# A change to a kernel

A Trainium2 kernel in Tile for eight cores. Each change is traced through the code before it is run; then its result is given, and at the end why.

## The inputs

From the reference program:

~~~python
D_MODEL = 1024
BATCH = 1
SEQ = 256
DEPTH = 2
CTX_LEN = 256
GRID_W = 64
N_MIXERS = 2
N_HEADS = 8
HEAD_DIM = 64
V_DIM = 2 * HEAD_DIM
QK_WIDTH = N_HEADS * 2 * HEAD_DIM
V_WIDTH = N_HEADS * V_DIM
ROPE_THETA = 10000.0
ROPE_PAIRS = HEAD_DIM // 4
N_FOURIER_GROUPS = 4
FOURIER_GROUP = D_MODEL // N_FOURIER_GROUPS
D_FF = 2816
N_MOD = 9
Q_BLOCK = 128
EPS = 1e-6
N_ATTN_LAYERS = (DEPTH + N_MIXERS - 1) // N_MIXERS
N_FOURIER_LAYERS = DEPTH // N_MIXERS
kernel_name = "hybrid_diffattn_fnet_macaron_dit_block"
_drawn_inputs = setup_float32
def setup_float32(seed: int = 0) -> dict:
    key = jax.random.key(0)
    ks = jax.random.split(key, 24)
    nrm = jax.random.normal
    f32 = jnp.float32
    NA, NF = N_ATTN_LAYERS, N_FOURIER_LAYERS
    return {
        "x": nrm(ks[0], (BATCH, SEQ, D_MODEL), f32),
        "c": nrm(ks[1], (BATCH, D_MODEL), f32),
        "ctx": nrm(ks[2], (BATCH, CTX_LEN, D_MODEL), f32),
        "c_ctx": nrm(ks[3], (D_MODEL,), f32),
        "norm_g": 1.0 + 0.05 * nrm(ks[4], (DEPTH, 3, D_MODEL), f32),
        "w_mod": 0.5 * nrm(ks[5], (DEPTH, D_MODEL, N_MOD * D_MODEL), f32) * D_MODEL ** -0.5,
        "b_mod": 0.01 * nrm(ks[6], (DEPTH, N_MOD * D_MODEL), f32),
        "ffn1_w_gu": nrm(ks[7], (DEPTH, D_MODEL, 2 * D_FF), f32) * D_MODEL ** -0.5,
        "ffn1_w_d": nrm(ks[8], (DEPTH, D_FF, D_MODEL), f32) * D_FF ** -0.5,
        "ffn2_w_gu": nrm(ks[9], (DEPTH, D_MODEL, 2 * D_FF), f32) * D_MODEL ** -0.5,
        "ffn2_w_d": nrm(ks[10], (DEPTH, D_FF, D_MODEL), f32) * D_FF ** -0.5,
        "attn_w_qkv": nrm(ks[11], (NA, D_MODEL, 2 * QK_WIDTH + V_WIDTH), f32) * D_MODEL ** -0.5,
        "attn_w_o": nrm(ks[12], (NA, V_WIDTH, D_MODEL), f32) * V_WIDTH ** -0.5,
        "attn_q_g": 1.0 + 0.05 * nrm(ks[13], (NA, HEAD_DIM), f32),
        "attn_k_g": 1.0 + 0.05 * nrm(ks[14], (NA, HEAD_DIM), f32),
        "attn_lam_q1": 0.1 * nrm(ks[15], (NA, HEAD_DIM), f32),
        "attn_lam_k1": 0.1 * nrm(ks[16], (NA, HEAD_DIM), f32),
        "attn_lam_q2": 0.1 * nrm(ks[17], (NA, HEAD_DIM), f32),
        "attn_lam_k2": 0.1 * nrm(ks[18], (NA, HEAD_DIM), f32),
        "attn_sub_g": 1.0 + 0.05 * nrm(ks[19], (NA, V_DIM), f32),
        "fourier_w": nrm(ks[20], (NF, D_MODEL, D_MODEL), f32) * D_MODEL ** -0.5,
    }
def setup_float32(seed=0):
    import zlib
    import numpy as np
    out = dict(_drawn_inputs(seed))
    spreads = {}
    factors = {'norm_g': 2.694,
     'b_mod': 3.318,
     'attn_q_g': 8.0,
     'attn_k_g': 8.0,
     'attn_lam_q1': 6.559,
     'attn_lam_k1': 8.0,
     'attn_lam_q2': 6.974,
     'attn_lam_k2': 8.0,
     'attn_sub_g': 4.837}
    for name, (base, spread) in spreads.items():
        noise = np.random.default_rng([zlib.crc32(name.encode()), seed]).standard_normal(out[name].shape)
        drawn = base * np.exp(spread * noise) if base else spread * noise
        out[name] = __import__('jax').numpy.asarray(drawn.astype(out[name].dtype))
    for name, factor in factors.items():
        out[name] = (out[name] * factor).astype(out[name].dtype)
    return out
def setup_inputs():
    return {k: jnp.asarray(v).astype(jnp.bfloat16) for k, v in setup_float32(0).items()}
~~~

## The kernel

This version passes the check below. Parts that the changes do not touch are left out, as marked.

~~~python
import math
import numpy as np
import ml_dtypes
import concourse.bass as bass
from concourse import mybir
A8 = ("core_a", "core_b", "hbm")
ALU = mybir.AluOpType
AF = mybir.ActivationFunctionType
AX = mybir.AxisListType
F32, F16, BF, I32 = mybir.dt.float32, mybir.dt.float16, mybir.dt.bfloat16, mybir.dt.int32
GRP = [list(range(8))]
FF = 352
MT = ((0, 128), (128, 128), (256, 96))
def input_shard_spec():
    return {
        "c": (None, A8),
        "c_ctx": (A8,),
        "w_mod": (None, A8, None),
        "ffn1_w_d": (None, A8, None),
        "ffn2_w_d": (None, A8, None),
        "attn_w_o": (None, A8, None),
        "fourier_w": (None, None, A8),
    }
def _consts():
    n = np.arange(256)
    ang = 2 * np.pi * np.outer(n, n) / 256
    C = (np.cos(ang) / 16).reshape(2, 128, 256).transpose(1, 0, 2).reshape(128, 512)
    S = (np.sin(ang) / 16).reshape(2, 128, 256).transpose(1, 0, 2).reshape(128, 512)
# ... lines 29 to 37 left out
    cols = np.tile(np.arange(64, dtype=np.float32), 4)
# ... lines 39 to 42 left out
    st = np.zeros((128, 256), np.float32)
# ... lines 44 to 46 left out
        st[p] = sin[:, ax, i] * (-1.0 if hh == 0 else 1.0)
    kf = np.concatenate([ct, st], axis=1).astype(np.float32)
    return k16, kbf, kf
def kernel(tc, ins, outs):
    nc = tc.nc
    V, S, P, T, Y = nc.vector, nc.scalar, nc.gpsimd, nc.tensor, nc.sync
    ET = mybir.EngineType
    NOSYNC = mybir.DependencyInfo(mybir.DependencyClass.NoSync, mybir.DependencyReason.DATA)
    SYNC = mybir.DependencyInfo(mybir.DependencyClass.Sync, mybir.DependencyReason.DATA)
# ... lines 56 to 58 left out
    with tc.sbuf_pool(name="sb", bufs=1) as sb, tc.sbuf_pool(name="wk", bufs=2) as wk, tc.psum_pool(name="ps", bufs=1) as ps, tc.manual_schedule(engines={ET.PE, ET.Activation, ET.DVE, ET.SP, ET.Pool}):
        def bank(tag, bufs, dt=F32):
            return ps.tile([128, 512] if dt == F32 else [128, 1024], dt, tag=tag, bufs=bufs, name=tag)
        def gu_bank(dt=F32):
            return bank("gu", 3, dt)
        def dn_bank(dt=F32):
            return bank("dn", 3, dt)
        def sm_bank(dt=F32):
            return bank("sm", 2, dt)
        MW = {"m0": 32, "m1": 64, "m2": 24, "m3": 72}
# ... lines 69 to 72 left out
        def ld(out, in_, after=None):
            i = Y.dma_start(out=out, in_=in_)
            if paced[0]:
                tc.add_manual_dep(i.ins, loads[-paced[0]].ins.name, SYNC, reason="pace")
            if after is not None:
                tc.add_manual_dep(i.ins, after.ins.name, SYNC, reason="pace")
            loads.append(i)
            return i
        craw = sb.tile([128, 2], BF, name="craw")
        doh = nc.inline_tensor(np.repeat(np.eye(8, dtype=np.float32), 128, axis=0), name="doh")
        dsel = nc.inline_tensor(np.tile(np.eye(16), (8, 1)).astype(np.float16), name="dsel")
        wm0 = sb.tile([128, 9216], BF, tag="wm", name="wm0")
        k16 = sb.tile([128, 1792], F16, name="k16s")
        kbf = sb.tile([128, 512], BF, name="kbfs")
        kfl = sb.tile([128, 512], F32, name="kfls")
        id16, perm16 = k16[:, 0:128], k16[:, 128:256]
        idbf, blk64, on1024, on128 = kbf[:, 0:128], kbf[:, 128:256], kbf[:, 256:384], kbf[:, 384:512]
        xt = [wk.tile([128, 1024], BF, tag="rv", bufs=4, name=f"xt{g}") for g in range(4)]
        xo = sb.tile([64, 1024], BF, name="xo")
        bm = sb.tile([72, 2, 128], BF, name="bm")
        ng = sb.tile([48, 128], BF, name="ng")
        tok = [ins["ctx"][0][0:128, :], ins["ctx"][0][128:256, :], ins["x"][0][0:128, :], ins["x"][0][128:256, :]]
        wgu, wd = {}, {}
        def ld_gu(l, f, parts=1):
            w = sb.tile([128, 8, 2, FF], BF, name=f"wgu{l}{f}")
            wgu[l, f] = w
            n = 8 // parts
            out = []
            for j in range(2):
                src = ins[f"ffn{f}_w_gu"][l][:, bass.ds(pid * FF + j * 2816, FF)].rearrange("(k p) f -> p k f", p=128)
                for q in range(parts):
                    out.append(lambda o=w[:, q * n:(q + 1) * n, j, :], s=src[:, q * n:(q + 1) * n, :], **kw: ld(o, s, **kw))
            return out
        def ld_d(l, f, **kw):
            w = sb.tile([128, 3, 1024], BF, name=f"wd{l}{f}")
            ld(w[:, 0:2, :], ins[f"ffn{f}_w_d"][l][0:256, :].rearrange("(k p) f -> p k f", p=128), **kw)
            ld(w[0:96, 2, :], ins[f"ffn{f}_w_d"][l][256:352, :])
            wd[l, f] = w
        S.dma_start(out=craw[:, 0:1], in_=ins["c"][0].rearrange("(p o) -> p o", o=1))
        S.dma_start(out=craw[:, 1:2], in_=ins["c_ctx"].rearrange("(p o) -> p o", o=1))
# ... lines 113 to 121 left out
        eps = sb.tile([128, 1], F32, name="eps")
        V.memset(eps[:], 1e-6)
        mhalf = sb.tile([128, 1], F32, name="mhalf")
        V.memset(mhalf[:], -0.5)
        epsr = sb.tile([1, 128], F32, name="epsr")
        V.memset(epsr[:], 1e-6)
        ones1 = sb.tile([1, 128], F32, name="ones1")
        V.memset(ones1[:], 1.0)
        wz = sb.tile([128, 128], F16, name="wz")
        V.memset(wz[:], 0.0)
        def warm(n, tile=None):
            tile = sm_bank() if tile is None else tile
            for _ in range(n):
                T.matmul(tile[:, 0:128], lhsT=wz[:], rhs=wz[:], start=True, stop=True)
        def rsqrt(out, v, w, name):
            t = wk.tile([128, w], F32, tag=f"rs_t{w}", name=name + "t")
            u = wk.tile([128, w], F32, tag=f"rs_u{w}", name=name + "u")
# ... lines 139 to 150 left out
            V.scalar_tensor_tensor(out, u[:], 1.5, out, ALU.add, ALU.mult)
        def run(*gens):
            gens = list(gens)
            while gens:
                for g in list(gens):
                    if next(g, StopIteration) is StopIteration:
                        gens.remove(g)
        def late(g, n):
            for _ in range(n):
                yield
            yield from g
        opened = []
        def out_tile(kind):
            c = kind[0]
            if c == "p":
                return wk.tile([128, 8, 128], F16, tag="rv", bufs=4, name="rv")
            if c == "h":
                return wk.tile([128, 8, 8, 16], F16, tag="hall", bufs=4, name="hall")
            if c == "m":
                return sb.tile([128, 8, MW[kind]], F32, name="mr" + kind)
            if c == "s":
                return wk.tile([128, 1], F32, tag="rft", name="rft")
            if c == "q":
                return wk.tile([128, 1024], F16, tag="rv", bufs=4, name="rq")
            if c == "f":
                return sb.tile([128, 8, 2, 16], F16, name="fr")
            return wk.tile([128, 1024], BF, tag="xr", name="oall")
        def view(kind, t):
            if kind[0] == "h":
                return t[:].rearrange("p r a t -> p r (a t)")
            if kind[0] == "f":
                return t[:].rearrange("p a h t -> p a (h t)")
            return t[:]
        def open_next():
            if not order or opened:
                return
            kind = order.pop(0)
            t = out_tile(kind)
            o = view(kind, t)
            cm = tc.collective(replica_groups=GRP, shared_outs=[o], sems=1, stream=kind)
            opened.append((kind, t, o, cm, cm.__enter__()))
        def exchange(kind, in_):
            print("ORD", kind, flush=True)
            order.append(kind)
            open_next()
            k2, t, o, cm, cc = opened.pop()
            assert k2 == kind, (k2, kind)
            c = kind[0]
            pat = dict(rearrange="R p S f -> S p R f") if c in "pf" else dict(rearrange="R (S t) f -> S (R t) f") if c == "q" else dict(repeat="R p f -> S (R p) f" if c in "os" else "R p f -> S p R f")
            inc = cc.remote_dma_broadcast_einops(o, in_, remote_sem=cc.sems[0], **pat)
            cc.wait_inc(cc.sems[0], inc, acquire=[o])
            cm.__exit__(None, None, None)
            open_next()
            return t
        wms = [wm0]
        cs = sb.tile([128, 2], F16, name="cs")
        S.activation(cs[:], craw[:], AF.Silu)
        cop = {}
        cz = sb.tile([128, 32], F16, name="cz")
        P.memset(cz[:], 0.0)
        S.copy(cz[:, 0:1], cs[:, 0:1])
        def mods_partial(l, b0, b1, nv, name, stream):
            n = b1 - b0
            pm = sm_bank()
            for b in range(b0, b1):
                T.matmul(pm[:, (b - b0) * nv:(b - b0 + 1) * nv], lhsT=wms[l][:, b * 128:(b + 1) * 128], rhs=cs[:, 0:nv], start=True, stop=True)
            mine = sb.tile([128, n * nv], F32, name=name + "p")
            cop[name] = V.tensor_copy(mine[:], pm[:, 0:n * nv])
            return exchange(stream, mine[:])
        def mods_tail(l, n, n1):
            pm = gu_bank()
            mine = sb.tile([128, n], F32, name="m1p")
            for b in range(n):
                T.matmul(pm[:, b:b + 32], lhsT=wms[l][:, b * 128:(b + 1) * 128], rhs=cz[:], start=True, stop=True)
                if b == n1:
                    yield
            yield
            V.tensor_copy(mine[:], pm[:, 0:n])
            yield exchange("m3", mine[:])
        bt = sb.tile([128, 2, 72], F32, name="bt")
        gt = sb.tile([128, 2, 3, 8], F32, name="gt")
        md = {(0, 0): sb.tile([128, 9, 8], F32, name="md00"), (0, 1): sb.tile([128, 9, 8], F32, name="md01"), (1, 0): sb.tile([128, 9, 8], F32, name="md10")}
        md16 = {}
        coef = {}
        def mods_finish(l, every, b0, b1, nv):
            n = b1 - b0
            tot = sb.tile([128, n * nv], F32, name=f"mt{l}{b0}")
            last["tot"] = V.tensor_reduce(tot[:], every[:].rearrange("p r f -> p f r"), AX.X, ALU.add)
            for v in reversed(range(nv)):
                V.tensor_tensor(md[l, v][:].rearrange("p k a -> p (k a)")[:, b0:b1], tot[:].rearrange("p (n v) -> p n v", v=nv)[:, :, v], bt[:, l, b0:b1], ALU.add)
        def mod_ab(l, v, j):
            a = sb.tile([128, 8], F32, name=f"ca{l}{v}{j}")
            V.scalar_tensor_tensor(a[:], md[l, v][:, 3 * j + 1, :], 1.0, gt[:, l, j, :], ALU.add, ALU.mult)
            coef[l, v, j] = (a, md[l, v][:, 3 * j, :])
        def mod_b16(l, j, vs):
            W = 32 if len(vs) == 1 else 2
            t = sb.tile([128, 8, W], F16, name=f"sh{l}{j}")
            if W > 2:
                P.memset(t[:], 0.0)
            for i, v in enumerate(vs):
                V.tensor_scalar(t[:, :, i], md[l, v][:, 3 * j, :], 16.0 if (l, j) == (1, 1) else 1.0, None, ALU.mult)
            md16[l, j] = t
        def mod_gate(l, v, j):
            if j == 1:
                coef[l, v, "g", j] = md[l, v][:, 5, :]
            else:
                g = sb.tile([128, 8], F32, name=f"cg{l}{v}{j}")
                V.tensor_scalar(g[:], md[l, v][:, 3 * j + 2, :], 8.0 if (l, j) == (0, 0) else 0.5, None, ALU.mult)
                coef[l, v, "g", j] = g[:]
        ss = [sb.tile([128, 1], F32, name=f"ss{g}") for g in range(4)]
        r0 = [sb.tile([128, 1], F32, name=f"r0{g}") for g in range(4)]
        xT = {}
        def stat(g, eng):
            junk = wk.tile([128, 1024], F16, tag="junk", name="junk")
            if eng is S:
                S.activation(junk[:], xt[g][:], AF.Square, scale=1 / 32, accum_out=ss[g][:])
            else:
                V.scalar_tensor_tensor(junk[:], xt[g][:], 1 / 1024, xt[g][:], ALU.mult, ALU.mult, accum_out=ss[g][:])
            if g == 0:
                V.tensor_scalar(ss[g][:], ss[g][:], 1e-6, None, ALU.add)
                run(rsqrt(r0[g][:], ss[g][:], 1, "r0n"))
            else:
                P.tensor_scalar(ss[g][:], ss[g][:], 1e-6, None, ALU.add)
                P.tensor_tensor(r0[g][:], ss[g][:], mhalf[:], ALU.pow)
        def xnorm_v(g):
            xr = wk.tile([128, 1024], F16, tag="xr", name="xr")
            V.tensor_scalar(xr[:], xt[g][:], r0[g][:], None, ALU.mult)
            return xr
        xrs = {}
        def xnorm(g, split=False):
            xr = xrs.pop(g) if g in xrs else xnorm_v(g)
            pxs = [dn_bank(F16), dn_bank(F16)] if split else [dn_bank(F16)] * 2
            for a in range(8):
                T.transpose(pxs[a // 4][:, a * 128:(a + 1) * 128], xr[:, a * 128:(a + 1) * 128], id16)
            xT[g] = pxs
        h0 = [wk.tile([128, 8, 8, 16], F16, tag="hall", bufs=4, name=f"h0{g}").rearrange("p r a t -> p (r a t)").rearrange("p (a q) -> p a q", a=8) for g in range(4)]
        def h0_evac(g, eng):
            a_, b_ = coef[0, 1 if g < 2 else 0, 0]
            for a in KO:
                src = xT[g][a // 4][:, a * 128:(a + 1) * 128]
                if eng is V or (eng is None and a < 4):
                    V.tensor_scalar(h0[g][:, a, :], src, a_[:, a:a + 1], b_[:, a:a + 1], ALU.mult, ALU.add)
                else:
                    S.activation(h0[g][:, a, :], src, AF.Identity, bias=b_[:, a:a + 1], scale=a_[:, a:a + 1])
        KO = (0, 4, 1, 5, 2, 6, 3, 7)
# ... lines 296 to 317 left out
        wq = sb.tile([128, 8, 3, 128], BF, name="wq")
# ... lines 319 to 331 left out
        qkg = sb.tile([128, 2], BF, name="qkg")
        sg = sb.tile([128, 1], BF, name="sg")
        lamv = sb.tile([1, 4, 64], BF, name="lamv")
        wo = sb.tile([128, 1024], BF, name="wo")
        gu11, gu12 = [], []
        def late_loads(after):
            Y.dma_start(out=sel[:], in_=dsel[:, :])
            Y.dma_start(out=oh[:], in_=doh[bass.ds(pid * 128, 128), :])
            paced[0] = 3
            for k, i in enumerate(ld_gu(0, 2, 2)):
                i(**(dict(after=after) if k == 0 else {}))
            wm1 = sb.tile([128, 9216], BF, tag="wm", name="wm1")
            wms.append(wm1)
            for j in range(6):
                ld(wm1[:, j * 1536:(j + 1) * 1536], ins["w_mod"][1][:, j * 1536:(j + 1) * 1536])
            ld(k16[:, 256:1792], d16[:, 256:1792])
            ld(wf[:], ins["fourier_w"][0].rearrange("(g k p) f -> p g k f", g=4, p=128))
            ld_d(0, 2)
            gu11.extend(ld_gu(1, 1, 2))
            paced[0] = 2
        def loads_3():
            gu11[0](after=last["sl"])
            gu11[1]()
            gu11[2]()
            gu11[3]()
            ld_d(1, 1)
            gu12.extend(ld_gu(1, 2, 2))
        def loads_4():
            gu12[0](after=last["sl"])
            paced[0] = 3
            gu12[1]()
            gu12[2]()
            gu12[3]()
        def loads_5():
            ld_d(1, 2, after=last["sl"])
        wf = sb.tile([128, 4, 2, 128], BF, name="wf")
        oh = sb.tile([128, 8], F32, name="oh")
        sel = sb.tile([128, 16], F16, name="sel")
        own5 = sb.tile([128, 1], F32, name="own5")
# ... lines 371 to 378 left out
        def tick(n=1):
            for _ in range(n):
                if bg and next(bg[0], StopIteration) is StopIteration:
                    bg.pop(0)
        def flush():
            while bg:
                tick()
        def gu_mm(mi, rhs, l, f, mid=None):
            m0, mw = MT[mi]
            pg = gu_bank()
            for j in range(2):
                for i, k in enumerate(KO):
                    T.matmul(pg[0:mw, j * 128:(j + 1) * 128], lhsT=wgu[l, f][:, k, j, m0:m0 + mw], rhs=rhs(k), start=(i == 0), stop=(i == 7))
                if j == 0 and mid is not None:
                    mid()
            return pg
        def gu_vec(act, mi, pg, bias=None):
            mw = MT[mi][1]
            sl = wk.tile([128, 128], F32, tag="sl", bufs=3, name="sl")
            if bias is None:
                S.activation(sl[0:mw, :], pg[0:mw, 0:128], AF.Silu)
                V.scalar_tensor_tensor(act[0:mw, mi, :], pg[0:mw, 128:256], 0.0625, sl[0:mw, :], ALU.mult, ALU.mult)
            else:
                last["sl"] = S.activation(sl[0:mw, :], pg[0:mw, 0:128], AF.Silu, bias=bias[0:mw, mi:mi + 1])
                V.scalar_tensor_tensor(act[0:mw, mi, :], pg[0:mw, 128:256], bias[0:mw, 3 + mi:4 + mi], sl[0:mw, :], ALU.add, ALU.mult)
        def ffn_gu(rhs, l, f, between=()):
            act = wk.tile([128, 3, 128], F16, tag="act", bufs=3, name="act")
            between = list(between)
            for mi in range(3):
                gu_vec(act, mi, gu_mm(mi, rhs, l, f))
                if between:
                    b = between.pop(0)
                    if b is not None:
                        b()
            return act
        def ffn_bias2(l, f, j, mk):
            pm = mk()
            for jj in range(2):
                for mi, (m0, mw) in enumerate(MT):
                    c = jj * 3 + mi
                    for k in range(8):
                        T.matmul(pm[0:mw, c * 32:c * 32 + 32], lhsT=wgu[l, f][:, k, jj, m0:m0 + mw], rhs=md16[l, j][:, k, :], start=(k == 0), stop=(k == 7))
            yield
            t = sb.tile([128, 6], F32, name=f"gb{l}{f}")
            for c0, c1, mw in ((0, 2, 128), (2, 3, 96), (3, 5, 128), (5, 6, 96)):
                V.tensor_scalar(t[0:mw, c0:c1], pm[0:mw, c0 * 32:c1 * 32:32], 1.0, None, ALU.mult)
            yield t
        def ffn_bias(l, f, j, mk):
            b = ffn_bias2(l, f, j, mk)
            next(b)
            return next(b)
        def down(act, w, kts, gate, stream, mid=None, mk=None):
            part = wk.tile([128, 8, 8, 16], F16, tag="part", bufs=3, name="part")
# ... lines 432 to 441 left out
            for a in range(4):
                S.activation(part[:, :, a, :], pds[0][:, a * 128:(a + 1) * 128].rearrange("p (s t) -> p s t", s=8), AF.Identity, scale=gate[:, a:a + 1])
            V.tensor_tensor(part[:].rearrange("p s a t -> p a s t")[:, 4:8], pds[1][:].rearrange("p (a s t) -> p a s t", a=4, s=8), gate[:, 4:8, None, None].to_broadcast([128, 4, 8, 16]), ALU.mult)
            return exchange("p" + stream, part[:].rearrange("p s a t -> p s (a t)"))
        def ffn_down(act, l, f, gate, stream, mid=None):
            return down(lambda mi, mw: act[0:mw, mi, :], lambda mi, mw, a: wd[l, f][0:mw, mi, a * 128:(a + 1) * 128], [(i, m[1]) for i, m in enumerate(MT)], gate, stream, mid)
        def resid_sum(rv, xr):
            psu = sm_bank()
            for r in range(8):
                T.matmul(psu[:, 0:128], lhsT=id16, rhs=rv[:, r, :], start=(r == 0), stop=(r == 7))
            return V.tensor_tensor(xr[:].rearrange("p a t -> p (a t)"), xr[:].rearrange("p a t -> p (a t)"), psu[:, 0:128], ALU.add)
        st = ("0", "1")
        acts = [None] * 4
        hA = [None] * 4
        def normA(g):
            a_, b_ = coef[0, 1 if g < 2 else 0, 1]
            resid_sum(rvs[g], xres[g])
            sq = wk.tile([128, 8, 16], BF, tag="sq", bufs=3, name="sq")
            S.activation(sq[:], xres[g][:], AF.Square)
            xa = wk.tile([128, 8, 16], F32, tag="xaf", name="xaf")
            V.tensor_tensor(xa[:], xres[g][:], a_[:, :, None].to_broadcast([128, 8, 16]), ALU.mult)
            yield
            pm = sm_bank()
            for a in range(8):
                T.matmul(pm[:, 0:16], lhsT=on1024, rhs=sq[:, a, :], start=(a == 0), stop=(a == 7))
            rr = wk.tile([128, 16], F32, tag="rr", bufs=3, name="rr")
            S.activation(rr[:], pm[:, 0:16], AF.Ln, bias=eps[:])
            S.activation(rr[:], rr[:], AF.Exp, scale=-0.5)
            V.tensor_tensor(xa[:], xa[:], rr[:, None, :].to_broadcast([128, 8, 16]), ALU.mult)
            xs = wk.tile([128, 8, 16], F16, tag="xa", bufs=3, name="xs")
            last["xs"] = V.tensor_tensor(xs[:], xa[:], b_[:, :, None].to_broadcast([128, 8, 16]), ALU.add)
            hA[g] = exchange("h" + st[g % 2], xs[:].rearrange("p a t -> p (a t)"))
        rvs = [None] * 4
        xres = []
        def own_rows():
            po = sm_bank(BF)
            for a in range(8):
                T.transpose(po[:, a * 64:(a + 1) * 64], xo[:, a * 128:(a + 1) * 128], idbf[0:64, 0:64])
            for g in range(4):
                t = sb.tile([128, 8, 16], F32, name=f"xres{g}")
                V.tensor_copy(t[:], po[:, 0:512].rearrange("p (a q) -> p a q", a=8)[:, :, g * 16:(g + 1) * 16])
                xres.append(t)
        mm = {}
        def m01_send():
            mm["01"] = mods_partial(0, 16, 48, 2, "m01", "m1")
        gf = sb.tile([128, 2, 2], F32, name="gf")
        qkg16 = sb.tile([128, 2], F16, name="qkg16")
        def qk_gains():
            V.tensor_copy(qkg16[:], qkg[:])
            pgx = sm_bank()
            T.matmul(pgx[:, 0:2], lhsT=id16, rhs=qkg16[:], start=True, stop=True)
            T.matmul(pgx[:, 2:4], lhsT=perm16, rhs=qkg16[:], start=True, stop=True)
            V.tensor_copy(gf[:].rearrange("p s j -> p (s j)"), pgx[:, 0:4])
            V.tensor_scalar(gf[:, :, 0], gf[:, :, 0], 0.125, None, ALU.mult)
        lp = sb.tile([1, 2, 64], F32, name="lp")
        ls = sb.tile([1, 2], F32, name="ls")
        le = sb.tile([1, 2], F32, name="le")
        nl = sb.tile([1, 1], F32, name="nl")
        sgs = sb.tile([128, 1], F32, name="sgs")
        def lam_1():
            V.tensor_tensor(lp[:], lamv[:, 0::2, :], lamv[:, 1::2, :], ALU.mult)
            V.tensor_reduce(ls[:], lp[:], AX.X, ALU.add)
            V.tensor_scalar(sgs[:], sg[:], 0.8, None, ALU.mult)
        stat(2, S)
        acts[0] = ffn_gu(lambda k: h0[0][:, k, :], 0, 1, between=(None, lambda: xrs.update({2: xnorm_v(2)})))
        stat(3, S)
        acts[1] = ffn_gu(lambda k: h0[1][:, k, :], 0, 1, between=(lambda: (xnorm(2), h0_evac(2, V)), lambda: (m01_send(), loads_2(cop["m01"]), xrs.update({3: xnorm_v(3)})), lambda: xnorm(3)))
        acts[2] = ffn_gu(lambda k: h0[2][:, k, :], 0, 1, between=(lambda: h0_evac(3, V), None, own_rows))
        mods_finish(0, mm["01"], 16, 48, 2)
        for v in (1, 0):
            mod_gate(0, v, 0)
            mod_ab(0, v, 1)
        mod_gate(0, 0, 1)
        rvs[0] = ffn_down(acts[0], 0, 1, coef[0, 1, "g", 0], st[0])
        acts[3] = ffn_gu(lambda k: h0[3][:, k, :], 0, 1, between=(qk_gains, lam_1))
        S.preload_act_table_set("natural_log_exp_and_others")
        S.activation(le[:], ls[:], AF.Exp)
        ctab = sb.tile([128, 2, 2, 256], F32, name="ctab")
        for s in range(2):
            for j in range(2):
                V.tensor_scalar(ctab[:, s, j, :], kfl[:, s * 256:(s + 1) * 256], gf[:, s, j:j + 1], None, ALU.mult)
        rvs[1] = ffn_down(acts[1], 0, 1, coef[0, 1, "g", 0], st[1])
        V.scalar_tensor_tensor(nl[:], le[:, 1:2], -0.2, le[:, 0:1], ALU.add, ALU.subtract)
        na = [normA(g) for g in range(4)]
        next(na[0])
        rvs[2] = ffn_down(acts[2], 0, 1, coef[0, 0, "g", 0], st[0], lambda: run(na[0]))
        next(na[1])
        rvs[3] = ffn_down(acts[3], 0, 1, coef[0, 0, "g", 0], st[1], lambda: run(na[1]))
        gb = {}
        qk = sb.tile([128, 2, 256], F16, name="qk")
        kc = sb.tile([128, 256], F16, name="kc")
        vtok = sb.tile([128, 4, 128], F16, name="vtok")
        def proj(g):
            pk = dn_bank()
            js = (1, 2) if g < 2 else (0, 1, 2)
            for j in js:
                for k in range(8):
                    T.matmul(pk[:, j * 128:(j + 1) * 128], lhsT=wq[:, k, j, :], rhs=hA[g][:, :, k, :], start=(k == 0), stop=(k == 7))
            return pk
        def qkv(g, pk):
            n0 = 1 if g < 2 else 0
            nn = 2 - n0
            t0 = (g % 2) * 128
            W = nn * 128
            r16 = wk.tile([128, 2, 128], F16, tag="r16", name="r16")
            sq = wk.tile([128, 2, 128], BF, tag="hsq", name="hsq")
            S.activation(sq[:, n0:2, :], pk[:, n0 * 128:256].rearrange("p (j t) -> p j t", t=128), AF.Square)
            V.tensor_copy(r16[:, n0:2, :], pk[:, n0 * 128:256].rearrange("p (j t) -> p j t", t=128))
            vT = wk.tile([128, 128], F16, tag="vT", name="vT")
            S.copy(vT[:], pk[:, 256:384])
            yield
            if g >= 2:
                psw = gu_bank()
                T.matmul(psw[:, 0:256], lhsT=perm16, rhs=r16[:].rearrange("p j t -> p (j t)"), start=True, stop=True)
            pm = sm_bank()
            T.matmul(pm[:, 0:W], lhsT=blk64, rhs=sq[:, n0:2, :].rearrange("p j t -> p (j t)"), start=True, stop=True)
            yield
            r = wk.tile([128, 2, 128], F32, tag="hr", name="hr")
            rf = r[:, n0:2, :].rearrange("p j t -> p (j t)")
            S.activation(rf, pm[:, 0:W], AF.Ln, bias=eps[:])
            S.activation(rf, rf, AF.Exp, scale=-0.5)
            if g >= 2:
                warm(12)
                m1 = wk.tile([128, 2, 128], F32, tag="m1", name="m1")
                m2 = wk.tile([128, 2, 128], F32, tag="m2", name="m2")
                V.tensor_tensor(m1[:], r16[:], ctab[:, 0, :, t0:t0 + 128], ALU.mult)
                V.tensor_tensor(m2[:], psw[:, 0:256].rearrange("p (j t) -> p j t", j=2), ctab[:, 1, :, t0:t0 + 128], ALU.mult)
                V.tensor_tensor(m1[:], m1[:], m2[:], ALU.add)
                V.tensor_tensor(qk[:, :, t0:t0 + 128], m1[:], r[:], ALU.mult)
            else:
                V.scalar_tensor_tensor(kc[:, t0:t0 + 128], r16[:, 1, :], gf[:, 0, 1:2], r[:, 1, :], ALU.mult, ALU.mult)
            yield
            pv = sm_bank(F16)
            T.transpose(pv[:, 0:128], vT[:], id16)
            S.copy(vtok[:, g, :], pv[:, 0:128])
        pq = sb.tile([128, 8, 2, 128], F16, name="pq")
        def fold(s, mk):
            pps = []
            for mt in range(2):
                pp = mk()
                pps.append(pp)
                for kt in range(2):
                    o = 256 + s * 512 + kt * 256 + mt * 128
                    T.matmul(pp[:].rearrange("p (g f) -> p g f", g=4), lhsT=k16[:, o:o + 128], rhs=wf[:, :, kt, :], start=(kt == 0), stop=(kt == 1))
            yield
            V.tensor_copy(pq[:, 0::2, s, :], pps[0][:].rearrange("p (g f) -> p g f", g=4))
            S.copy(pq[:, 1::2, s, :], pps[1][:].rearrange("p (g f) -> p g f", g=4))
        pks = [proj(0)]
        next(na[2])
        run(na[2])
        pks.append(proj(1))
        next(na[3])
        run(na[3])
        late_loads(last["xs"])
        pks.append(proj(2))
        m02 = mods_partial(0, 48, 72, 1, "m02", "m2")
        q0, q1, q2 = [qkv(g, pks[g]) for g in range(3)]
        next(q0)
        next(q1)
        run(q0, q1)
        next(q2)
        next(q2)
        pks.append(proj(3))
        run(q2, late(qkv(3, pks[3]), 0))
        mods_finish(0, m02, 48, 72, 1)
# ... lines 607 to 609 left out
        pnl = sm_bank()
        T.matmul(pnl[:, 0:1], lhsT=ones1[:], rhs=nl[:], start=True, stop=True)
        nlam = sb.tile([128, 1], F32, name="nlam")
        V.tensor_copy(nlam[:], pnl[:, 0:1])
        es, dg = {}, {}
        def scores(qb, c):
            pS = dn_bank() if (qb, c) == (1, 1) else gu_bank()
            q_ = qk[c * 64:(c + 1) * 64, 0, qb * 128:(qb + 1) * 128]
            T.matmul(pS[:, 0:256], lhsT=q_, rhs=kc[c * 64:(c + 1) * 64, :], start=True, stop=True)
            T.matmul(pS[:, 256:512], lhsT=q_, rhs=qk[c * 64:(c + 1) * 64, 1, :], start=True, stop=True)
            nm = wk.tile([128, 1], F32, tag="nm", bufs=4, name="nm")
            V.tensor_reduce(nm[:], pS[:], AX.X, ALU.max, negate=True)
            yield
            e = wk.tile([128, 512], F16, tag="e", bufs=4, name="e")
            z = wk.tile([128, 1], F32, tag="z", bufs=4, name="z")
            S.activation(e[:], pS[:], AF.Exp, bias=nm[:], accum_out=z[:])
            yield
            yield
            r = wk.tile([128, 1], F32, tag="rz", bufs=4, name="rz")
            V.reciprocal(r[:], z[:])
            d = wk.tile([128, 128], F16, tag="dg", bufs=4, name="dg")
# ... lines 631 to 635 left out
        on, pTs, aTs, pOs, ros = {}, {}, {}, {}, {}
        def att_t(qb):
            pT = [sm_bank(), sm_bank()] if qb == 0 else [dn_bank(), dn_bank()]
            for c in range(2):
                for kb in range(4):
                    T.matmul(pT[kb // 2][:, (kb % 2) * 128:(kb % 2 + 1) * 128], lhsT=es[qb, c][:, kb * 128:(kb + 1) * 128], rhs=dg[qb, c][:], start=(c == 0 and kb % 2 == 0), stop=(c == 1 and kb % 2 == 1))
            aT = wk.tile([128, 512], F16, tag="aT", name="aT")
            S.copy(aT[:, 0:256], pT[0][:, 0:256])
            V.tensor_copy(aT[:, 256:512], pT[1][:, 0:256])
            aTs[qb] = aT
        def att_pv(qb):
            pO = gu_bank()
            for kb in range(4):
                T.matmul(pO[:, 0:128], lhsT=vtok[:, kb, :], rhs=aTs[qb][:, kb * 128:(kb + 1) * 128], start=(kb == 0), stop=(kb == 3))
            osq = wk.tile([128, 128], BF, tag="osq", name="osq")
            S.activation(osq[:], pO[:, 0:128], AF.Square)
            pOs[qb] = pO, osq
        def att_rms(qb):
            pm = sm_bank()
            T.matmul(pm[:, 0:128], lhsT=on128, rhs=pOs[qb][1][:], start=True, stop=True)
            ro = wk.tile([128, 128], F32, tag="ro", name="ro")
            S.activation(ro[:], pm[:, 0:128], AF.Ln, bias=eps[:])
            S.activation(ro[:], ro[:], AF.Exp, scale=-0.5)
            t = wk.tile([128, 128], F16, tag="on", name="on")
            V.scalar_tensor_tensor(t[:], pOs[qb][0][:, 0:128], sgs[:], ro[:], ALU.mult, ALU.mult)
            on[qb] = t
        def att_out(qb, mk):
            rvs[2 + qb] = down(lambda mi, mw: on[qb][:], lambda mi, mw, a: wo[:, a * 128:(a + 1) * 128], [(0, 128)], coef[0, 0, "g", 1], st[qb], mk=mk)
        run(scores(0, 0), late(scores(0, 1), 0), late(scores(1, 0), 1), late(scores(1, 1), 1))
        gb[0, 2] = ffn_bias(0, 2, 2, dn_bank)
        warm(6, gu_bank())
        att_t(0)
        att_t(1)
# ... lines 669 to 671 left out
        att_rms(1)
        warm(10, gu_bank())
        att_out(0, dn_bank)
        att_out(1, gu_bank)
        S.preload_act_table(AF.Silu)
        m1g = mods_tail(1, 72, 48)
        next(m1g)
        run(fold(0, sm_bank))
        def none():
            pass
        RC = 0.4464307894023197
        def rms_mm(pm, sq):
            T.matmul(pm, lhsT=epsr[:], rhs=ones1[:, 0:16], start=True, stop=False)
            for a in range(8):
                T.matmul(pm, lhsT=on1024, rhs=sq[:, a, :], start=False, stop=(a == 7))
        def rsqrt2(out, v, w):
            t = wk.tile([128, w], F32, tag=f"rs_t{w}", name="rt_")[0:out.shape[0], :]
            V.tensor_scalar(out.bitcast(I32), v.bitcast(I32), -0.5, 1596981248.0, ALU.mult, ALU.add)
            yield
            V.tensor_tensor(t, out, out, ALU.mult)
            yield
            V.tensor_tensor(t, t, v, ALU.mult)
            yield
            V.scalar_tensor_tensor(t, t, -3.1110840511271336, t, ALU.add, ALU.mult)
            yield
            V.scalar_tensor_tensor(out, t, 4.351175813981286, out, ALU.add, ALU.mult)
            yield
        rF = {}
        def normf(g):
            resid_sum(rvs[g], xres[g])
            xs = wk.tile([128, 8, 16], F16, tag="xa", bufs=3, name="xs")
            V.tensor_tensor(xs[:], xres[g][:], coef[1, 0, 1][0][:, :, None].to_broadcast([128, 8, 16]), ALU.mult)
            hA[g] = exchange("h" + st[g % 2], xs[:].rearrange("p a t -> p (a t)"))
            sq = wk.tile([128, 8, 16], BF, tag="sq", bufs=3, name="sq")
            S.activation(sq[:], xres[g][:], AF.Square)
            yield
            pm = sm_bank()
            T.matmul(pm[0:16, 0:1], lhsT=epsr[:, 0:16], rhs=ones1[:, 0:1], start=True, stop=False)
            for a in range(8):
                T.matmul(pm[0:16, 0:1], lhsT=sq[:, a, :], rhs=on1024[:, 0:1], start=False, stop=(a == 7))
            yield
            rr = wk.tile([128, 1], F32, tag="rrf", name="rrf")
            yield from rsqrt2(rr[0:16, :], pm[0:16, 0:1], 1)
            rF[g] = exchange("s" + st[g % 2], rr[0:16, :])
        def norm(g, j, l):
            resid_sum(rvs[g], xres[g])
            sq = wk.tile([128, 8, 16], BF, tag="sq", bufs=3, name="sq")
            S.activation(sq[:], xres[g][:], AF.Square)
            xa = wk.tile([128, 8, 16], F32, tag="xaf", name="xaf")
            V.tensor_tensor(xa[:], xres[g][:], coef[l, 0, j][0][:, :, None].to_broadcast([128, 8, 16]), ALU.mult)
            yield
            pm = sm_bank()
            rms_mm(pm[:, 0:16], sq)
            yield
            rr = wk.tile([128, 16], F32, tag="rr", bufs=3, name="rr")
            yield from rsqrt2(rr[:], pm[:, 0:16], 16)
            xs = wk.tile([128, 8, 16], F16, tag="xa", bufs=3, name="xs")
            add = (l, j) == (1, 0)
            V.scalar_tensor_tensor(xa[:] if add else xs[:], xa[:], RC, rr[:, None, :].to_broadcast([128, 8, 16]), ALU.mult, ALU.mult)
            if add:
                V.tensor_tensor(xs[:], xa[:], coef[l, 0, j][1][:, :, None].to_broadcast([128, 8, 16]), ALU.add)
            hA[g] = exchange("h" + st[g % 2], xs[:].rearrange("p a t -> p (a t)"))
        def steps(g, n=99):
            for _ in range(n):
                if next(g, StopIteration) is StopIteration:
                    break
        def ffn_layer(l, f, gate, bias, gen3=None, gen2=None, a0=none, a2=none, amid=none, b0=none, b2=none, post=none, dn=None, late2=False):
            act = [wk.tile([128, 3, 128], F16, tag="act", bufs=3, name="act") for _ in range(2)]
            def tile_of(i, mi, mid=None, end=none):
                h = hA[2 + i]
                pg = gu_mm(mi, lambda k: h[:, :, k, :], l, f, mid)
                end()
                gu_vec(act[i], mi, pg, bias)
# ... lines 745 to 764 left out
        wdg = sb.tile([128, 3, 1024], F16, name="wdg")
        gbc = []
        g16 = sb.tile([128, 8], F16, name="g16")
        def gate_rows():
            V.tensor_copy(g16[:], coef[1, 0, "g", 2])
            gbc.append(wk.tile([128, 1024], F16, tag="part", bufs=3, name="gbc"))
            for h in range(2):
                pg = gu_bank()
                for q in range(4):
                    a = h * 4 + q
                    T.matmul(pg[:, q * 128:(q + 1) * 128], lhsT=g16[:, a:a + 1].to_broadcast([128, 128]), rhs=id16, start=(q == 0), stop=(q == 3))
                S.copy(gbc[0][:, h * 512:(h + 1) * 512], pg[:])
        def gate_fold(k):
            mw = MT[k][1]
            V.tensor_tensor(wdg[0:mw, k, :], wd[1, 2][0:mw, k, :], gbc[0][0:mw, :], ALU.mult)
        def down_tok(act, l, f, gate, stream, mid=None):
            part = wk.tile([128, 1024], F16, tag="part", bufs=3, name="part")
            pds = [dn_bank(), dn_bank()]
            for h, mi in ((0, 0), (0, 1), (1, 0), (1, 1), (0, 2), (1, 2)):
                mw = MT[mi][1]
                T.matmul(pds[h][:], lhsT=act[0:mw, mi, :], rhs=wdg[0:mw, mi, h * 512:(h + 1) * 512], start=(mi == 0), stop=(mi == 2))
            V.tensor_copy(part[:, 0:512], pds[0][:])
            S.copy(part[:, 512:1024], pds[1][:])
            return exchange("q" + stream, part[:])
        xhl = [sb.tile([128, 2, 8, 16], BF, name=f"xhl{i}") for i in range(2)]
        def x_split(i):
            V.tensor_copy(xhl[i][:, 0], xres[2 + i][:])
            V.tensor_tensor(xhl[i][:, 1], xres[2 + i][:], xhl[i][:, 0], ALU.subtract)
        def x_tok(i):
            ps_ = [sm_bank(), sm_bank()] if i == 0 else [gu_bank(), gu_bank()]
            for h in range(2):
                for q in range(4):
                    for s in range(2):
                        T.matmul(ps_[h][0:16, q * 128:(q + 1) * 128], lhsT=xhl[i][:, s, h * 4 + q, :], rhs=idbf, start=(q == 0 and s == 0), stop=False)
            return ps_
        psx = {}
        stores = []
        def final(i):
            for h in range(2):
                T.matmul(psx[i][h][0:16, :], lhsT=sel[:], rhs=rvs[2 + i][:, h * 512:(h + 1) * 512], start=False, stop=True)
            ot = wk.tile([16, 1024], BF, tag="junk", name="ot")
            lc = V.tensor_copy(ot[:, 0:512], psx[i][0][0:16, :])
            S.copy(ot[:, 512:1024], psx[i][1][0:16, :])
            oall = exchange("o" + st[i], ot[:])
            stores.append(oall)
            if i == 1:
                for k, t in enumerate(stores):
                    o = Y.dma_start(out=outs[0][0][k * 128:(k + 1) * 128, :], in_=t[:])
                    if k == 0:
                        tc.add_manual_dep(o.ins, lc.ins.name, SYNC, reason="after the last partials")
        e2 = norm(2, 2, 0)
        steps(e2, 1)
        next(m1g)
        steps(e2, 1)
        e3 = norm(3, 2, 0)
        steps(e2)
        warm(12, gu_bank())
        steps(e3, 1)
        warm(6, gu_bank())
        steps(e3)
        mm["1"] = next(m1g)
        gb[1, 1] = sb.tile([128, 6], F32, name="gb11")
        P.memset(gb[1, 1][:], 0.0)
        def mods1_fin():
            mods_finish(1, mm["1"], 0, 72, 1)
            mod_ab(1, 0, 0)
        def mods1_rest():
            warm(12, gu_bank())
            mod_gate(1, 0, 0)
            for j in (1, 2):
                mod_ab(1, 0, j)
                mod_gate(1, 0, j)
                mod_b16(1, j, (0,))
            oj = sb.tile([128, 8], F32, name="oj")
            V.tensor_tensor(oj[:], oh[:], coef[1, 0, "g", 1], ALU.mult)
            V.tensor_reduce(own5[:], oj[:], AX.X, ALU.add)
        ffn_layer(0, 2, coef[0, 0, "g", 2], gb[0, 2], gen2=norm(2, 0, 1), a0=loads_3, b0=mods1_fin, post=mods1_rest, late2=True)
        ffn_layer(1, 1, coef[1, 0, "g", 0], gb[1, 1], gen3=norm(3, 0, 1), gen2=normf(2), a0=loads_4, a2=lambda: run(fold(1, gu_bank)), b0=loads_5)
        pf = dn_bank()
        def four_proj(g):
            hc = wk.tile([128, 8, 128], F16, tag="xr", name="hc")
            hv = hA[g][:].rearrange("p r a t -> p a r t")
            V.tensor_copy(hc[:, 0:6, :].rearrange("p a (r t) -> p a r t", r=8), hv[:, 0:6])
            S.copy(hc[:, 6:8, :].rearrange("p a (r t) -> p a r t", r=8), hv[:, 6:8])
            ph = dn_bank()
            for n_, k in enumerate((0, 1, 6, 2, 3, 7, 4, 5)):
                T.matmul(ph[:, 0:256], lhsT=hc[:, k, :], rhs=pq[:, k, :, :].rearrange("p s f -> p (s f)"), start=(n_ == 0), stop=(n_ == 7))
            return ph
        def four_tok(g, ph):
            i = g - 2
            t = wk.tile([128, 256], F16, tag="hp", name="hp")
            V.tensor_scalar(t[:], ph[:, 0:256], rF[g][:], RC, ALU.mult, ALU.mult)
            for s in range(2):
                o = 256 + (0 if s == 0 else 1024) + i * 256
                T.matmul(pf[:, 0:256], lhsT=t[:, s * 128:(s + 1) * 128], rhs=k16[:, o:o + 256], start=(i == 0 and s == 0), stop=(i == 1 and s == 1))
            if i == 0:
                for k in range(8):
                    T.matmul(pf[:, 0:1], lhsT=pq[:, k, 0, :], rhs=md16[1, 1][:, k, 0:1], start=False, stop=False)
# ... lines 863 to 872 left out
        fo = sb.tile([128, 8, 2, 16], F16, name="fo")
# ... lines 874 to 879 left out
        pm = gu_bank()
        rr = wk.tile([128, 32], F32, tag="rr2", name="rr2")
        xaf, xsq = [], []
        for g in (2, 3):
            V.tensor_tensor(xres[g][:], xres[g][:], fr[:, :, g - 2, :], ALU.add)
            sq = wk.tile([128, 8, 16], BF, tag="sq", bufs=3, name="sq")
# ... lines 886 to 888 left out
        for g in (2, 3):
            for a in range(8):
                T.matmul(pm[:, (g - 2) * 16:(g - 1) * 16], lhsT=on1024, rhs=xsq[g - 2][:, a, :], start=False, stop=(a == 7 and g == 3))
            xa = wk.tile([128, 8, 16], F32, tag="xaf", name="xaf")
# ... lines 893 to 898 left out
        for g in (2, 3):
            xs = wk.tile([128, 8, 16], F16, tag="xa", bufs=3, name="xs")
            V.scalar_tensor_tensor(xs[:], xaf[g - 2][:], RC, rr[:, None, (g - 2) * 16:(g - 1) * 16].to_broadcast([128, 8, 16]), ALU.mult, ALU.mult)
            hA[g] = exchange("h" + st[g % 2], xs[:].rearrange("p a t -> p (a t)"))
        gb[1, 2] = next(gb12)
# ... lines 904 to 911 left out
~~~

## The check

Each version is built for the chip and then run in the instruction-level simulator with its race detector on. The run must end, and the outputs must be finite and agree with the reference within bounds. A version can fail by a data race, a semaphore race, a deadlock, NaN or inf, wrong values, a read of memory that it has not written, or a refusal by the build. The simulator fills memory that was never written with NaN and refuses most reads of bytes that still belong to an earlier tile. Tile gives a tile its slot at its first write; tiles of one tag take their slots in the order in which the code first writes them, while other ready work may be reordered; a deadlock over slots is found when the kernel is built.

## Change 1, to the kernel above

~~~diff
--- before.py
+++ after.py
@@ -453,6 +453,23 @@
         st = ("0", "1")
         acts = [None] * 4
         hA = [None] * 4
+        RC = 0.4464307894023197
+        def rms_mm(pm, sq):
+            T.matmul(pm, lhsT=epsr[:], rhs=ones1[:, 0:16], start=True, stop=False)
+            for a in range(8):
+                T.matmul(pm, lhsT=on1024, rhs=sq[:, a, :], start=False, stop=(a == 7))
+        def rsqrt2(out, v, w):
+            t = wk.tile([128, w], F32, tag=f"rs_t{w}", name="rt_")[0:out.shape[0], :]
+            V.tensor_scalar(out.bitcast(I32), v.bitcast(I32), -0.5, 1596981248.0, ALU.mult, ALU.add)
+            yield
+            V.tensor_tensor(t, out, out, ALU.mult)
+            yield
+            V.tensor_tensor(t, t, v, ALU.mult)
+            yield
+            V.scalar_tensor_tensor(t, t, -3.1110840511271336, t, ALU.add, ALU.mult)
+            yield
+            V.scalar_tensor_tensor(out, t, 4.351175813981286, out, ALU.add, ALU.mult)
+            yield
         def normA(g):
             a_, b_ = coef[0, 1 if g < 2 else 0, 1]
             resid_sum(rvs[g], xres[g])
@@ -462,12 +479,17 @@
             V.tensor_tensor(xa[:], xres[g][:], a_[:, :, None].to_broadcast([128, 8, 16]), ALU.mult)
             yield
             pm = sm_bank()
-            for a in range(8):
-                T.matmul(pm[:, 0:16], lhsT=on1024, rhs=sq[:, a, :], start=(a == 0), stop=(a == 7))
             rr = wk.tile([128, 16], F32, tag="rr", bufs=3, name="rr")
-            S.activation(rr[:], pm[:, 0:16], AF.Ln, bias=eps[:])
-            S.activation(rr[:], rr[:], AF.Exp, scale=-0.5)
-            V.tensor_tensor(xa[:], xa[:], rr[:, None, :].to_broadcast([128, 8, 16]), ALU.mult)
+            if g < 2:
+                rms_mm(pm[:, 0:16], sq)
+                yield from rsqrt2(rr[:], pm[:, 0:16], 16)
+                V.scalar_tensor_tensor(xa[:], xa[:], RC, rr[:, None, :].to_broadcast([128, 8, 16]), ALU.mult, ALU.mult)
+            else:
+                for a in range(8):
+                    T.matmul(pm[:, 0:16], lhsT=on1024, rhs=sq[:, a, :], start=(a == 0), stop=(a == 7))
+                S.activation(rr[:], pm[:, 0:16], AF.Ln, bias=eps[:])
+                S.activation(rr[:], rr[:], AF.Exp, scale=-0.5)
+                V.tensor_tensor(xa[:], xa[:], rr[:, None, :].to_broadcast([128, 8, 16]), ALU.mult)
             xs = wk.tile([128, 8, 16], F16, tag="xa", bufs=3, name="xs")
             last["xs"] = V.tensor_tensor(xs[:], xa[:], b_[:, :, None].to_broadcast([128, 8, 16]), ALU.add)
             hA[g] = exchange("h" + st[g % 2], xs[:].rearrange("p a t -> p (a t)"))
@@ -512,22 +534,21 @@
             mod_gate(0, v, 0)
             mod_ab(0, v, 1)
         mod_gate(0, 0, 1)
+        na = [normA(g) for g in range(4)]
+        gb = {}
         rvs[0] = ffn_down(acts[0], 0, 1, coef[0, 1, "g", 0], st[0])
-        acts[3] = ffn_gu(lambda k: h0[3][:, k, :], 0, 1, between=(qk_gains, lam_1))
+        rvs[1] = ffn_down(acts[1], 0, 1, coef[0, 1, "g", 0], st[1])
+        acts[3] = ffn_gu(lambda k: h0[3][:, k, :], 0, 1, between=(lambda: mm.update({"02": mods_partial(0, 48, 72, 1, "m02", "m2")}), lambda: (next(na[0]), qk_gains()), lambda: (run(na[0]), lam_1())))
+        next(na[1])
         S.preload_act_table_set("natural_log_exp_and_others")
         S.activation(le[:], ls[:], AF.Exp)
+        rvs[2] = ffn_down(acts[2], 0, 1, coef[0, 0, "g", 0], st[0], lambda: run(na[1]))
+        rvs[3] = ffn_down(acts[3], 0, 1, coef[0, 0, "g", 0], st[1])
         ctab = sb.tile([128, 2, 2, 256], F32, name="ctab")
         for s in range(2):
             for j in range(2):
                 V.tensor_scalar(ctab[:, s, j, :], kfl[:, s * 256:(s + 1) * 256], gf[:, s, j:j + 1], None, ALU.mult)
-        rvs[1] = ffn_down(acts[1], 0, 1, coef[0, 1, "g", 0], st[1])
         V.scalar_tensor_tensor(nl[:], le[:, 1:2], -0.2, le[:, 0:1], ALU.add, ALU.subtract)
-        na = [normA(g) for g in range(4)]
-        next(na[0])
-        rvs[2] = ffn_down(acts[2], 0, 1, coef[0, 0, "g", 0], st[0], lambda: run(na[0]))
-        next(na[1])
-        rvs[3] = ffn_down(acts[3], 0, 1, coef[0, 0, "g", 0], st[1], lambda: run(na[1]))
-        gb = {}
         qk = sb.tile([128, 2, 256], F16, name="qk")
         kc = sb.tile([128, 256], F16, name="kc")
         vtok = sb.tile([128, 4, 128], F16, name="vtok")
@@ -561,7 +582,8 @@
             S.activation(rf, pm[:, 0:W], AF.Ln, bias=eps[:])
             S.activation(rf, rf, AF.Exp, scale=-0.5)
             if g >= 2:
-                warm(12)
+                if g == 3:
+                    warm(8)
                 m1 = wk.tile([128, 2, 128], F32, tag="m1", name="m1")
                 m2 = wk.tile([128, 2, 128], F32, tag="m2", name="m2")
                 V.tensor_tensor(m1[:], r16[:], ctab[:, 0, :, t0:t0 + 128], ALU.mult)
@@ -593,20 +615,25 @@
         next(na[3])
         run(na[3])
         late_loads(last["xs"])
+        q0, q1 = [qkv(g, pks[g]) for g in range(2)]
+        next(q0)
+        next(q1)
         pks.append(proj(2))
-        m02 = mods_partial(0, 48, 72, 1, "m02", "m2")
-        q0, q1, q2 = [qkv(g, pks[g]) for g in range(3)]
+        q2 = qkv(2, pks[2])
+        next(q2)
         next(q0)
         next(q1)
         run(q0, q1)
         next(q2)
+        pks.append(proj(3))
         next(q2)
-        pks.append(proj(3))
-        run(q2, late(qkv(3, pks[3]), 0))
-        mods_finish(0, m02, 48, 72, 1)
+        q3 = qkv(3, pks[3])
+        next(q3)
+        mods_finish(0, mm["02"], 48, 72, 1)
         mod_ab(0, 0, 2)
         mod_gate(0, 0, 2)
         mod_b16(0, 2, (0,))
+        run(q3, q2)
         pnl = sm_bank()
         T.matmul(pnl[:, 0:1], lhsT=ones1[:], rhs=nl[:], start=True, stop=True)
         nlam = sb.tile([128, 1], F32, name="nlam")
@@ -676,26 +703,8 @@
         S.preload_act_table(AF.Silu)
         m1g = mods_tail(1, 72, 48)
         next(m1g)
-        run(fold(0, sm_bank))
         def none():
             pass
-        RC = 0.4464307894023197
-        def rms_mm(pm, sq):
-            T.matmul(pm, lhsT=epsr[:], rhs=ones1[:, 0:16], start=True, stop=False)
-            for a in range(8):
-                T.matmul(pm, lhsT=on1024, rhs=sq[:, a, :], start=False, stop=(a == 7))
-        def rsqrt2(out, v, w):
-            t = wk.tile([128, w], F32, tag=f"rs_t{w}", name="rt_")[0:out.shape[0], :]
-            V.tensor_scalar(out.bitcast(I32), v.bitcast(I32), -0.5, 1596981248.0, ALU.mult, ALU.add)
-            yield
-            V.tensor_tensor(t, out, out, ALU.mult)
-            yield
-            V.tensor_tensor(t, t, v, ALU.mult)
-            yield
-            V.scalar_tensor_tensor(t, t, -3.1110840511271336, t, ALU.add, ALU.mult)
-            yield
-            V.scalar_tensor_tensor(out, t, 4.351175813981286, out, ALU.add, ALU.mult)
-            yield
         rF = {}
         def normf(g):
             resid_sum(rvs[g], xres[g])
@@ -818,10 +827,12 @@
         steps(e2, 1)
         e3 = norm(3, 2, 0)
         steps(e2)
-        warm(12, gu_bank())
+        f0 = fold(0, dn_bank)
+        next(f0)
         steps(e3, 1)
         warm(6, gu_bank())
         steps(e3)
+        run(f0)
         mm["1"] = next(m1g)
         gb[1, 1] = sb.tile([128, 6], F32, name="gb11")
         P.memset(gb[1, 1][:], 0.0)
~~~

### Trace

**Step 1, the hunks in order.**
1. `RC`, `rms_mm` and `rsqrt2` move above `normA`, with no change in the code.
2. `normA` gets a branch. For g < 2 it uses `rms_mm` and `rsqrt2` (extra yields, tag `rs_t16`); otherwise Ln/Exp as before. It touches `sm`, `rr` and `xaf`.
3. `na` and `gb` are made earlier. Both ctx `ffn_down` calls precede `acts[3]`. `mods_partial(0, 48, 72, …)`, `next(na[0])`, `qk_gains`, `run(na[0])` and `lam_1` go into the gaps of `acts[3]`. The act-table preload and `ctab` move.
4. In `qkv`, `warm(12)` becomes `warm(8)` for g = 3 only.
5. The order of the `qkv` steps changes: `next(q2)` now precedes the second steps of `q0` and `q1`. Tags `r16`, `hsq`, `vT`, `hr`, `sm`, `dn`.
6. `run(fold(0, sm_bank))` and the old definitions go.
7. `fold(0, dn_bank)` is opened after `e2` and finished after `e3`, replacing a `warm(12, gu_bank())`.

**Step 2, names.** Does `normA` find its helpers? `RC`, `rms_mm` and `rsqrt2` are bound before the first `next(na[0])`, and `epsr`, `ones1` are memset near the top. `rvs[0]` and `rvs[1]` are assigned before `next(na[0])` and `next(na[1])`, since generators run only when advanced. `mm = {}` precedes `mm.update(...)`, and `mm["02"]` is read long after. `gb = {}` still precedes `gb[0, 2]`. `none` is still defined before `ffn_layer`. Names are settled.

**Step 3, the new norm.** Is the arithmetic the same quantity? `rms_mm` starts the group with `epsr` × `ones1`, which gives eps, then adds eight products with `on1024`; flags are start on the first, stop on a = 7. Ln had `bias=eps`, so eps is not lost. `rsqrt2` reads one PSUM operand per instruction, within the Trainium skill's PSUM page limit of one PSUM tensor input for VectorE. The factor `RC` is applied in the following multiply, as in `norm`. `rr[:]` is written whole before it is read. Values hold.

**Step 4, hall and rv slots.** `hall` has 4 slots, filled by `h0[0..3]`. `hA[0]` is fifth and takes the slot of `h0[0]`, whose last reader is `acts[0]`. `hA[1]` follows `acts[1]`, `hA[2]` follows `acts[2]`; `hA[3]` follows `acts[3]`. `rv` has 4: `rvs[0..3]` follow `xt[0..3]`, all read by `acts[1]`. `act` has 3: `acts[3]` reuses the slot of `acts[0]`, read by the first `ffn_down`. Each last reader is earlier in the code.

**Step 5, sm banks inside acts[3].** Two banks serve the m02 `pm`, then `psu`, then `pgx`, then the `pm` of `na[0]`. Each is drained on DVE before the second next one is written: `pm` by the copy in `mods_partial`, `psu` by the add in `resid_sum`, `pgx` by the copy to `gf`. No circle arises. `wms[0]` is read before `late_loads` writes `wm1` into the same tag. The tail of `wm0` is loaded in lines left out, so nothing is claimed about its load.

**Step 6, act table.** `na[0]` now needs only Square, and Silu of `acts[3]` precedes `S.preload_act_table_set(...)`. `le` has its Exp after `lam_1` wrote `ls`. `ctab` reads `gf` after `qk_gains`. Ordered.

**Step 7, the qkv order.** The pool is `wk`, `bufs=2`. In `qkv`, `r16 = wk.tile(..., tag="r16", name="r16")` carries no `bufs`; `hsq`, `vT` and `hr` carry none either. So each tag has two slots.

The code order by engine, from `q0, q1 = ...` on:
- `next(q0)`: ACT Square into hsq#0, DVE `V.tensor_copy(r16[...])` into r16#0, ACT copy into vT#0.
- `next(q1)`: the same into r16#1, hsq#1 and vT#1. Both slots of each tag are taken.
- `proj(2)`: PE, third `dn` bank.
- `next(q2)`: ACT Square into hsq#2, DVE copy into r16#2, ACT copy into vT#2.
- `next(q0)`, `next(q1)`: PE matmul of `blk64` into `pm` (sm, both banks).
- `run(q0, q1)`: ACT Ln and Exp, DVE `kc` from r16#0, then r16#1; then PE transpose of vT#0 and vT#1.

Is there room for r16#2 at its first write? r16#2 needs the slot of r16#0. The last reader of r16#0 is `V.scalar_tensor_tensor(kc[:, t0:t0 + 128], r16[:, 1, :], gf[:, 0, 1:2], r[:, 1, :], ...)`, in the third step of `q0`. That instruction is on DVE, and it comes after the r16#2 copy on DVE.

**Step 8, could DVE take kc first?** The body is under `tc.manual_schedule(engines={ET.PE, ET.Activation, ET.DVE, ET.SP, ET.Pool})`, which names DVE, so the written order is the DVE queue's order. The copy into r16#2 stands ahead of `kc` and waits for a release that only `kc` gives. VectorE's queue is strict FIFO by the Trainium skill's TensorE page, so nothing at run time passes the copy either. A circle of two instructions on one engine.

**Step 9, the other tags at the same place.** hsq#2: ACT waits for PE's `blk64` matmul of `q0`, which needs only hsq#0 and an sm bank, so this alone would clear. vT#2: ACT waits for PE's transpose of vT#0. That transpose writes `pv = sm_bank(F16)`; the two sm banks hold pm#0 and pm#1, and pm#0 is released by Ln on ACT, behind the copy into vT#2. A second circle, ACT to PE to ACT.

In the old order `run(q0, q1)` came before `next(q2)`, so r16#0 and vT#0 were finished before their third tiles were written.

**Step 10, the rest.** `q3` would take r16#1's slot, read by `q1` earlier: no circle. `fold(0, dn_bank)` holds two of three `dn` banks from `next(f0)` to `run(f0)`; between them `norm` uses sm and `warm` a gu bank, while `m1g` holds one gu bank of three. Fine. Dropping `warm` matmuls takes no data away.

**Step 11, weighing.** The deciding place is the first write of r16#2 in `next(q2)`: two slots, both held, and the releasing read later on the same ordered engine. The vT/sm circle repeats it. Slots are settled when the kernel is built, so the forecast is that the build finds a deadlock before any value is computed. The residual doubt is whether `manual_schedule` lets DVE and ACT depart from the written order.

Verdict before the run: it deadlocks (chance of passing: 8 in 100).

### Result

The version deadlocked.

~~~text
concourse.bass_interp.DeadlockException: Deadlock detected!
Tile sm_1173 (needed by I-1174, InstMatmult from kernel.py::597) is waiting for a slot of tag 'sm' (without tag= or offset=, a tile's tag is its name) of pool 'ps' (bufs=2); all of that tag's slots are held by sm_1161, sm_1163.
Tile r16_1155 (needed by I-1158, InstTensorCopy from kernel.py::570) is waiting for a slot of tag 'r16' (without tag= or offset=, a tile's tag is its name) of pool 'wk' (bufs=2); all of that tag's slots are held by r16_1118, r16_1124.
If the tiles on a line above must be live at the same time, raise bufs= for their tag or give some of them another tag.
Core 0, ins I-1160, InstTensorCopy from kernel.py::572 deadlocked waiting for instruction I-1158, InstTensorCopy from kernel.py::570 to complete in instruction I-1160
Core 0, ins I-1166, InstActivation from kernel.py::582 deadlocked waiting for instruction I-1160, InstTensorCopy from kernel.py::572 to start in instruction I-1166
Core 0, ins I-1167, InstActivation from kernel.py::583 deadlocked waiting for instruction I-1166, InstActivation from kernel.py::582 to complete in instruction I-1167
Core 0, ins I-1168, InstTensorScalarPtr from kernel.py::594 deadlocked waiting for instruction I-1167, InstActivation from kernel.py::583 to complete in instruction I-1168
Core 0, ins I-1168, InstTensorScalarPtr from kernel.py::594 deadlocked waiting for instruction I-1158, InstTensorCopy from kernel.py::570 to start in instruction I-1168
Core 0, ins I-1170, InstActivation from kernel.py::582 deadlocked waiting for instruction I-1166, InstActivation from kernel.py::582 to start in instruction I-1170
Core 0, ins I-1170, InstActivation from kernel.py::582 deadlocked waiting for instruction I-1167, InstActivation from kernel.py::583 to start in instruction I-1170
Core 0, ins I-1171, InstActivation from kernel.py::583 deadlocked waiting for instruction I-1170, InstActivation from kernel.py::582 to complete in instruction I-1171
[cut]
~~~

## Trying a fix

Steps 7 to 9 found it: r16_1155 is r16#2 (I-1158); r16_1118 and r16_1124 are r16#0 and r16#1; I-1168 is the `kc` read. sm_1173 is `pv`, behind sm_1161 and sm_1163. The early `next(q2)` needs a third r16 slot, and a third vT slot.

~~~diff
--- before.py
+++ after.py
@@ -565,9 +565,9 @@
             t0 = (g % 2) * 128
             W = nn * 128
-            r16 = wk.tile([128, 2, 128], F16, tag="r16", name="r16")
+            r16 = wk.tile([128, 2, 128], F16, tag="r16", bufs=3, name="r16")
             sq = wk.tile([128, 2, 128], BF, tag="hsq", name="hsq")
             S.activation(sq[:, n0:2, :], pk[:, n0 * 128:256].rearrange("p (j t) -> p j t", t=128), AF.Square)
             V.tensor_copy(r16[:, n0:2, :], pk[:, n0 * 128:256].rearrange("p (j t) -> p j t", t=128))
-            vT = wk.tile([128, 128], F16, tag="vT", name="vT")
+            vT = wk.tile([128, 128], F16, tag="vT", bufs=3, name="vT")
             S.copy(vT[:], pk[:, 256:384])
             yield
~~~

Both third tiles get a free slot, so the queues reach `kc` and the transposes. The fourth tiles reuse slots of `q0`, already read. hsq keeps two: its third write waits only for the `blk64` matmul of `q0`, which needs nothing later. The space grows by 512 + 256 = 768 bytes a partition, which likely fits. A fault hidden behind this one, in the moved exchanges or `fold(0, dn_bank)`, is the larger risk; none is seen in printed lines. Chance of passing: 82 in 100.

The patched version passed the check.

The passing run confirms that three `r16` and three `vT` slots clear the deadlock and that 768 more bytes a partition fit. The patch cures the fault and keeps the change's step order; it gives up only that space. The `vT` hunk was not tested alone, so its need is not proven; the patched version was not run on a chip. Running `q0` and `q1` out before `next(q2)` would also mend it, giving up that interleaving.

## Why change 1 failed

The rule is that, with the engine's order fixed, a tile whose tag has every slot held cannot be written when the read that frees a slot stands later on the same engine. It comes from the two-slot default of `wk` and from `tc.manual_schedule`, which names DVE. Before the change, `run(q0, q1)` stood ahead of `next(q2)`, so the tiles of `q0` and `q1` had been read before a third was written.

On a chip. The build stops while the instructions are being ordered, so no program exists and nothing reaches a chip.

The trace in hindsight. Steps 7 and 8 decided it and hold. Step 9's second circle, through `vT` and `sm`, is not the printed one: no `vT` tile is listed as waiting for a slot, likely because the copy into it is already held behind the `r16` copy. That circle follows from the code but was not run alone; the patched version removes it with `bufs=3`. Step 9's reading that `hsq` clears with two slots is borne out, since the patched version leaves that tag alone and passes. The result settles step 11's doubt on whether `manual_schedule` keeps the written order. Step 5 left the load of `wm0` open, its lines being left out; the passing run covers it.

To carry over. When generator steps are interleaved differently under a manual schedule, count the live tiles of each tag at each first write, and check that the last use freeing the slot neither stands later on the same engine nor waits, through other engines, for work that stands later on it.
